# A change to a kernel

A Trainium2 kernel in raw Bass. Each change is traced through the code before it is run; then its result is given, and at the end why.

## The inputs

From the reference program:

~~~python
D_MODEL = 1024
BATCH = 1
SEQ = 512
DEPTH = 2
GRID_W = 64
CTX_LEN = 256
EPS = 1e-6
F_MIN = 1e-6
A_HEAD_DIM = 128
A_HEADS = D_MODEL // (2 * A_HEAD_DIM)
A_WIDTH = A_HEADS * A_HEAD_DIM
HGRN_CHUNK = 64
B_GROUPS = 4
B_WIDTH = D_MODEL - A_WIDTH
B_GROUP_DIM = B_WIDTH // B_GROUPS
B_CHUNK = 128
EV_IN = 5 * A_WIDTH + 2 * B_WIDTH
C_WIDTH = D_MODEL // 4
C_GROUPS = 4
C_GROUP_DIM = C_WIDTH // C_GROUPS
MLA_V_DIM = 128
MLA_HEADS = (D_MODEL - C_WIDTH) // MLA_V_DIM
MLA_NOPE = 128
MLA_ROPE = 64
MLA_QK = MLA_NOPE + MLA_ROPE
Q_LORA = 384
KV_LORA = 256
OD_IN = C_WIDTH + Q_LORA + KV_LORA + MLA_ROPE
ROPE_THETA = 10000.0
ATTN_BLOCK = 128
D_FF = 2816
CONV_W = 3
DEPTH_2 = 1
DN_HEADS = 8
DN_DK = 128
DN_DV = 128
DN_QK_WIDTH = DN_HEADS * DN_DK
DN_WIDTH = DN_HEADS * DN_DV
CONV_K = 4
CHUNK = 64
DIL_CONFIGS = ((128, 1), (512, 4), (2048, 16))
HEADS_PER_GROUP = 4
ATTN_HEADS = HEADS_PER_GROUP * len(DIL_CONFIGS)
ATTN_HEAD_DIM = 64
N_IN = sum(IN_SPLITS)
def setup_inputs(seed=0):
    out = dict(first_inputs(seed))
    for name, value in second_inputs(seed + 1).items():
        if name != "x":
            out[name + "_2"] = value
    return out
def setup_inputs(seed=0):
    import zlib
    import numpy as np
    out = dict(_drawn_inputs(seed))
    spreads = {}
    factors = {'ctx': 6.292,
     'norm_mix_w': 7.522,
     'norm_ffn_w': 6.319,
     'ev_onorm_w': 8.0,
     'ev_vnorm_w': 8.0,
     'ev_bs': 3.466,
     'od_qa_norm_w': 8.0,
     'od_w_qb': 2.769,
     'od_kva_norm_w': 8.0,
     'od_q_norm_w': 8.0,
     'od_k_norm_w': 8.0,
     'ffn_conv_b': 8.0,
     'norm_w_2': 7.359,
     'ada_b_2': 8.0,
     'a_log_2': 2.986,
     'dn_norm_w_2': 8.0,
     'final_norm_w_2': 2.781}
    for name, (base, spread) in spreads.items():
        noise = np.random.default_rng([zlib.crc32(name.encode()), seed]).standard_normal(out[name].shape)
        drawn = base * np.exp(spread * noise) if base else spread * noise
        out[name] = jnp.asarray(drawn.astype(out[name].dtype))
    for name, factor in factors.items():
        out[name] = (out[name] * factor).astype(out[name].dtype)
    return out
~~~

## The kernel

This version passes the check below. Parts that the changes do not touch are left out, as marked.

~~~python
import concourse.bass as bass
from concourse import mybir
from contextlib import ExitStack
import itertools
F32 = mybir.dt.float32
F32R = mybir.dt.float32r
ALU = mybir.AluOpType
ACT = mybir.ActivationFunctionType
AX = mybir.AxisListType
P = 128
D = 1024
DT = D // P
CTX = 256
LAT = 512
TOK = CTX + LAT
# ... lines 16 to 27 left out
        self.raw = self.keep("w_raw", [P, 2, RING_W])
# ... lines 29 to 32 left out
        self.hi_done = ctx.enter_context(nc.semaphore("w_hi_done"))
        self.lo_done = ctx.enter_context(nc.semaphore("w_lo_done"))
        self.tiles = 0
# ... lines 36 to 39 left out
    def log_and_exp(self):
        self.nc.scalar.preload_act_table_set("natural_log_exp_and_others")
# ... lines 42 to 44 left out
    def signals(self, stage, names):
        new = [self.nc.alloc_semaphore(f"{stage}_{n}") for n in names.split()]
        self.current = self.current + new
        return new
# ... lines 49 to 67 left out
    def __init__(self, K, c, name, w_t, w_first, first, n, rows, scratch, bias, mod, buffers=None):
        nc = self.nc = K.nc
        self.w_t, self.w_first, self.first, self.n = w_t, w_first, first, n
        self.rows, self.scratch, self.bias, self.mod = rows, scratch, bias, mod
        self.vecs = rows.shape[1]
        self.raw, self.sum = buffers if buffers is not None else (
            c.enter_context(nc.sbuf_tensor(f"{name}_side_raw", [P, 2, D], F32)),
            c.enter_context(nc.sbuf_tensor(f"{name}_side_sum", [P, 2, self.vecs], F32)))
        loaded0, loaded1, self.summed, self.biased = K.signals(
            name, "side_loaded0 side_loaded1 side_summed side_biased")
        self.loaded = [loaded0, loaded1]
    @staticmethod
    def plan(start, n, tiles, phase=0):
# ... lines 81 to 106 left out
        self.K, self.hi, self.lo, self.x, self.segs, self.scales, self.waits = K, hi, lo, x, segs, scales, waits
        self.first = [self.PAIR + a - segs[0][0] for a, b, scale, shift in segs]
        self.pair_at = [0] + ([self.PAIR + TOK] if len(segs) > 1 else [])
        self.one_more, self.ready, self.shift_hi, self.hi_done, self.lo_done = K.signals(
            name, "one_more scale_ready shift_hi hi_done lo_done")
# ... lines 112 to 115 left out
        pair, last, half = self.PAIR, self.first[-1], T // 2
# ... lines 117 to 149 left out
    def lower(self, dve, f, i):
        nc = self.K.nc
        if i == 0:
            dve.wait_ge(self.ready, len(self.scales))
            dve.wait_ge(self.shift_hi, 1)
            for at, shift in self.shifts():
                nc.vector.tensor_tensor(self.lo[:, :, at], shift, self.hi[:, :, at].bitcast(F32), ALU.subtract)
        dve.wait_ge(self.hi_done, i + 1)
        for first, (a, b, scale, shift) in zip(self.first, self.segs):
            last = nc.vector.scalar_tensor_tensor(
                out=self.lo[:, i, first:first + b - a], in0=self.x[:, i, a:b], scalar=scale[:, i:i + 1],
                in1=self.hi[:, i, first:first + b - a].bitcast(F32), op0=ALU.mult, op1=ALU.subtract)
        last.then_inc(self.lo_done, 1)
class Flow:
    def __init__(self, K, c, name, w, n, kt, rhs_hi, rhs_lo, t0, T, on_act, on_dve, nxt, extra="", side=None,
# ... lines 165 to 167 left out
        self.K, self.name, self.w, self.n, self.kt, self.T, self.t0 = K, name, w, n, kt, T, t0
        self.nxt, self.side, self.rms_of, self.after, self.parts = nxt, side, rms_of, after, parts
        self.hi, self.lo = ([t[:, k, :] for k in range(kt)] if not isinstance(t, list) else t
                            for t in (rhs_hi, rhs_lo))
        self.on_act, self.on_dve, self.split_turn, self.ready = on_act, on_dve, split_turn, ready
        self.given_acc, self.scaled, self.makes, self.low_on_pool = acc, scaled, makes, low_on_pool
# ... lines 174 to 182 left out
        self.mm_done, self.free, self.more = names[0], names[1:a + 1], names[a + 1:]
        if rms_of is not None:
            self.square = square if square is not None else c.enter_context(
                nc.sbuf_tensor(f"{name}_square", [P, 3, T], F32))
            self.rms_ps = (rms_ps if rms_ps is not None else c.enter_context(
                nc.psum_tensor(f"{name}_rms_ps", [P, 1024], F32)))[:, 1024 - T:1024]
# ... lines 189 to 195 left out
        self.sequence, self.ahead = [(i, k) for i in range(n) for k in range(kt)], ({}, None)
# ... lines 197 to 199 left out
        K.split_ahead = self.then
# ... lines 201 to 207 left out
        at = self.T if self.scaled.pair_last(self.T) else 0
# ... lines 209 to 241 left out
        K, n = self.K, self.n
# ... lines 243 to 251 left out
        K, nc = self.K, self.K.nc
        def split(i):
            if i >= self.n + self.then:
                return
            g, width = self.tile(i)
            act.wait_ge(K.w_loaded[g % 2], 16 * (g // 2 + 1))
            for wait in self.matmuls_done(i - 2):
                act.wait_ge(*wait)
            nc.scalar.activation(K.whi[:, g % 2, 0:width], K.raw[:, g % 2, 0:width], ACT.Copy).then_inc(K.hi_done, 1)
# ... lines 261 to 289 left out
        K, nc = self.K, self.K.nc
        def split(i):
            if i >= self.n + self.then:
                return
            g, width = self.tile(i)
            pool.wait_ge(K.hi_done, g + 1)
            for wait in self.matmuls_done(i - 2):
                pool.wait_ge(*wait)
            nc.gpsimd.tensor_tensor(K.wlo[:, g % 2, 0:width], K.raw[:, g % 2, 0:width],
                                    K.whi[:, g % 2, 0:width].bitcast(F32), ALU.subtract).then_inc(K.lo_done, 1)
# ... lines 300 to 302 left out
        K, nc = self.K, self.K.nc
        def split(i):
            if self.low_on_pool or i >= self.n + self.then:
                return
            g, width = self.tile(i)
            dve.wait_ge(K.hi_done, g + 1)
            for wait in self.matmuls_done(i - 2):
                dve.wait_ge(*wait)
            nc.vector.tensor_tensor(K.wlo[:, g % 2, 0:width], K.raw[:, g % 2, 0:width],
                                    K.whi[:, g % 2, 0:width].bitcast(F32), ALU.subtract).then_inc(K.lo_done, 1)
# ... lines 313 to 332 left out
        for turn in range(self.kt):
# ... lines 334 to 343 left out
        K, nc = self.K, self.K.nc
# ... lines 345 to 377 left out
        at_piece, ahead = self.ahead
# ... lines 379 to 405 left out
def product(K, name, w, n, kt, rhs_hi, rhs_lo, t0, T, on_act, on_dve, nxt, extra="", side=None, rms_of=None,
            busy=0):
# ... lines 408 to 410 left out
        unread = c.enter_context(nc.psum_tensor(f"{name}_unread", [P, 512], F32))[:, 0:P] if busy else None
# ... lines 412 to 430 left out
def copy_out(K, dst, func, others=()):
    def take(act, f, i):
        act.wait_ge(f.mm_done, i + 1)
        f.took(K.nc.scalar.activation(dst[:, i, :], f.out(i), others[i] if i in others else func), i)
# ... lines 435 to 444 left out
def model_norm(K, name, x, t0, T, mods, hi=None, lo=None, plain=None, work=None,
               rows=None, given=True):
    nc = K.nc
    Q = 2
    pieces = [(s, s + Q) for s in range(0, DT, Q)]
    with ExitStack() as c:
# ... lines 451 to 453 left out
        ps = c.enter_context(nc.psum_tensor(f"{name}_ps", [P, 1024], F32))
        squared, total, logged, rooted, scaled, hi_done, rows_in = K.signals(
            name, "squared total logged rooted scaled hi_done rows_in")
        banks = [(1024 - T, T - LAT), (512, LAT)] if T > LAT else [(512, T)]
        with K.block() as block:
# ... lines 459 to 495 left out
            def _(dve):
# ... lines 497 to 499 left out
                def lower(s):
                    a, b = pieces[s]
                    dve.wait_ge(hi_done, s + 1)
                    for k in range(a, b):
                        for f, t, scale, shift in mods:
                            nc.vector.scalar_tensor_tensor(out=lo[:, k, f:t], in0=work[:, k, f:t],
                                                           scalar=shift[:, k:k + 1],
                                                           in1=hi[:, k, f:t].bitcast(F32),
                                                           op0=ALU.add, op1=ALU.subtract)
                for s, (a, b) in enumerate(pieces):
# ... lines 510 to 514 left out
                    last.then_inc(scaled, 1)
# ... lines 516 to 519 left out
def shifted(g, act, dst, i, signal):
    act.wait_ge(*g.freed(i))
    cols = [(0, CTX, 0), (CTX, TOK, 1)] if g.T > LAT else [(0, LAT, 1)]
    for a, b, v in cols:
        last = g.K.nc.scalar.activation(dst[:, a:b], dst[:, a:b], ACT.Identity, bias=g.K.shift[:, i % 2, v:v + 1])
    last.then_inc(signal, 1)
def times_roots(g, dve, dst, i):
    K, nc = g.K, g.K.nc
# ... lines 528 to 532 left out
def rooted_copy(dst):
    def take(dve, g, i):
        if i >= 2:
            dve.wait_ge(g.more[0], i - 1)
        times_roots(g, dve, dst[:, i, :], i)
# ... lines 538 to 540 left out
class Normed:
    def __init__(self, K, name, hi, lo, work, x, a, b, scale, shift, roots, plan):
        self.K, self.hi, self.lo, self.work, self.x, self.a, self.b = K, hi, lo, work, x, a, b
# ... lines 544 to 560 left out
    def lower(self, dve, g, i):
        for k in self.plan[i - 1] if i else []:
            dve.wait_ge(self.hi_out, k + 1)
            self.K.nc.vector.scalar_tensor_tensor(
                out=self.lo[:, k, :], in0=self.work[:, k % 2, :], scalar=self.shift[:, k:k + 1],
                in1=self.hi[:, k, :].bitcast(F32), op0=ALU.add, op1=ALU.subtract).then_inc(self.lo_out, 1)
class FeedForward:
    def __init__(self, K, c, name, x, t0, T, scaled, w_up, w_down, conv_w, conv_b, gates, nxt, acc, first,
                 hid_hi, hid_lo, pairs, side, plans, makes, square, rms_ps, normed=None):
        self.K, self.T, self.conv_w, self.conv_b = K, T, conv_w, conv_b
# ... lines 571 to 580 left out
        for f in range(2):
# ... lines 582 to 586 left out
            for m, (a, b) in enumerate(parts):
# ... lines 588 to 594 left out
                up = Flow(K, c, f"{name}_up{f}{m}", w_half[a * P:b * P, :], b - a, DT,
# ... lines 596 to 598 left out
                          side=(side, plan) if any(plan) else None,
                          acc=acc, after=prev, then=2, scaled=scaled if by_roots else None,
                          split_turn=1 if last else 0,
                          ready=[[(scaled.lo_done if by_roots else normed.lo_out, k + 1)] for k in range(DT)])
# ... lines 603 to 606 left out
            down = Flow(K, c, f"{name}_down{f}", w_half_down, DT, FH, hid_hi, hid_lo,
# ... lines 608 to 611 left out
                        ready=[[done[k]] for k in range(FH)])
# ... lines 613 to 676 left out
    def hidden(self, dve, g, i):
# ... lines 678 to 682 left out
        cols = [(0, CTX, 0), (CTX, TOK, 1)] if self.T > LAT else [(0, LAT, 1)]
# ... lines 684 to 703 left out
    def at(self, n, offset, shape, dt=F32):
        return self.nc.alloc_sbuf_tensor_at(f"{self.name}_{n}", shape, dt, offset=self.base + offset)
A_HEADS = 4
B_GROUPS = 4
# ... lines 708 to 711 left out
class Bounds:
# ... lines 713 to 715 left out
        self.up, self.e_done, self.p_inv, self.p_done, self.lb_done, self.ready = K.signals(
            "gf", "logits_up e_done p_inv p_done lb_done one_minus")
# ... lines 718 to 722 left out
    def dve(self, dve):
# ... lines 724 to 727 left out
        nc.vector.tensor_tensor(lb[:, 2, :], lb[:, 1, :], lb[:, 2, :], ALU.mult).then_inc(self.p_done, 1)
        dve.wait_ge(self.p_done, 1)
        nc.vector.tensor_tensor(lb[:, 3, :], lb[:, 2, :], lb[:, 2, :], ALU.subtract).then_inc(self.lb_done, 1)
        dve.wait_ge(self.lb_done, 1)
# ... lines 732 to 737 stand in the diff
        self.K, self.A, self.x, self.cols, self.mod, self.scale = K, A, x, cols, mod, scale
        self.c, self.bias, self.norm_w = col("c"), col("ada_b0"), col("norm_mix0")
        self.h_hi, self.h_lo, self.raw, self.square, self.weights, self.rows = h_hi, h_lo, raw, square, weights, rows
        self.rms_ps, self.row_ps, self.turn_ps, self.row = rms_ps, row_ps, turn_ps, row
        G = self.GROUPS
        self.x_in = K.signals("st", " ".join(f"x_in{m}" for m in range(G)))
# ... lines 744 to 752 stand in the diff
        K, A = self.K, self.A
        def ada(g, pieces=range(4)):
            for m in pieces:
                sp.dma_start(self.raw[g][m], A["ada0"][g * P:(g + 1) * P, m * D:(m + 1) * D]).then_inc(
                    self.ada_in[g][m], 16)
# ... lines 758 to 770 stand in the diff
    def act(self, act):
        K, nc, x = self.K, self.nc, self.x
        def square(i):
# ... lines 774 to 777 left out
            nc.scalar.activation(self.square[:, 1 + i % 2 if i else 0, :], x[:, i, :], ACT.Square).then_inc(
                self.squared, 1)
        def copy(g):
# ... lines 781 to 787 stand in the diff
        def upper(k):
            act.wait_ge(self.scaled, k + 1)
            for a, b, v in self.segs:
                last = nc.scalar.activation(self.h_hi[:, k, a:b], x[:, k, a:b], ACT.Identity,
                                            bias=self.mod[:, k, v:v + 1])
# ... lines 793 to 814 stand in the diff
        nc.scalar.activation(self.rows[0], self.rows[0], ACT.Silu).then_inc(self.rows_done, 1)
    def dve(self, dve):
# ... lines 817 to 822 stand in the diff
                dve.wait_ge(self.added, i - 1)
            nc.vector.tensor_tensor(self.square[:, 0, :], self.square[:, 0, :], self.square[:, 1 + i % 2, :],
# ... lines 825 to 833 stand in the diff
            for v in range(2):
                nc.vector.scalar_tensor_tensor(
                    out=self.scale[:, v, 2 * g:2 * g + 2], in0=mod[:, DT + 2 * g:DT + 2 * g + 2, v], scalar=1.0,
                    in1=self.norm_w[:, 2 * g:2 * g + 2], op0=ALU.add, op1=ALU.mult).then_inc(self.ready, 1)
        def times(k):
            dve.wait_ge(self.ready, 2 * (k // 2) + 2)
# ... lines 840 to 843 left out
            last.then_inc(self.scaled, 1)
        def lower(k):
            dve.wait_ge(self.modded, 2 * (k // 2) + 2)
            dve.wait_ge(self.hi_done, k + 1)
            for a, b, v in self.segs:
                last = nc.vector.scalar_tensor_tensor(out=self.h_lo[:, k, a:b], in0=x[:, k, a:b],
                                                      scalar=mod[:, k, v:v + 1], in1=self.h_hi[:, k, a:b].bitcast(F32),
                                                      op0=ALU.add, op1=ALU.subtract)
            last.then_inc(self.lo_done, 1)
        def split(g):
            dve.wait_ge(K.hi_done, g + 1)
            nc.vector.tensor_tensor(K.wlo[:, g, 0:D], K.raw[:, g, 0:D], K.whi[:, g, 0:D].bitcast(F32),
                                    ALU.subtract).then_inc(K.lo_done, 1)
        for g in range(self.GROUPS):
            modulate(g)
            if g == 0:
# ... lines 860 to 888 stand in the diff
                pe.wait_ge(self.added, DT - 2)
            else:
                pe.wait_ge(self.squared, DT)
            for at, width in ((0, CTX), (CTX, LAT)):
                last = nc.tensor.matmul(self.rms_ps[:, at:at + width], K.ones[:, :],
                                        self.square[:, 0 if first else 1 + (DT - 1) % 2, at:at + width],
                                        start=first, stop=not first)
            if not first:
# ... lines 897 to 913 stand in the diff
    n_chunks = TOK // CHUNK
    with ExitStack() as c:
        bounds = Bounds(K, c, lb_cols)
# ... lines 917 to 925 stand in the diff
            dst, func = ((q, ACT.Silu), (v, ACT.Copy), (z, ACT.Sigmoid), (z, ACT.Sigmoid))[i // H]
            f.took(nc.scalar.activation(dst[:, i - H * min(i // H, 2), :], f.out(i), func), i)
            if i == 0:
                bounds.act(act)
        def forget(dve, f, i):
# ... lines 931 to 938 left out
            if m == 0:
                dve.wait_ge(bounds.ready, 1)
            nc.vector.tensor_scalar(z[:, m, :], z[:, m, :], bounds.lb[:, 4, m:m + 1], bounds.lb[:, 3, m:m + 1],
# ... lines 942 to 949 stand in the diff
            for n in range(n_chunks):
                if n == 0:
                    for i in range(2 * H - 2, 2 * H):
                        pe.wait_ge(*flow.freed(i))
                if n >= 2:
                    pe.wait_ge(v_back, n - 1)
                for h in range(H):
                    last = nc.tensor.transpose(ps_t[n % 2][:, h * P:(h + 1) * P],
                                               v[:, h, n * CHUNK:(n + 1) * CHUNK], K.ident[:, :])
                last.then_inc(turned, 1)
                yield
                yield
        def turn_act(act):
            for n in range(n_chunks):
                yield
                act.wait_ge(turned, n + 1)
# ... lines 966 to 968 left out
        order = merged(even(flow.slots, 0, flow.slots),
                       even(2 * n_chunks, (2 * H + 1) * DT, (4 * H - 1) * DT))
        with K.block() as block:
            @block.sync
            def _(sp):
                start.sp(sp)
# ... lines 975 to 981 stand in the diff
                start.act(act)
                weave(order, flow.act(act), turn_act(act))
# ... lines 984 to 990 stand in the diff
                start.pe(pe)
                weave(order, flow.pe(pe), turn_pe(pe))
                K.keep_busy(unread, 10)
class Recurrence:
    def __init__(self, K, c, q, v, z, masks, masks_in, work, taken):
        nc = self.nc = K.nc
        self.K, self.q, self.v, self.z, self.masks_in = K, q, v, z, masks_in
        H = A_HEADS
# ... lines 999 to 1012 left out
        bank = [c.enter_context(nc.psum_tensor(f"gl_bank{m}", [P, 512], F32)) for m in range(4)]
# ... lines 1014 to 1054 left out
    def dve(self, dve):
        nc, H, NL, W = self.nc, A_HEADS, self.NL, self.W
# ... lines 1057 to 1067 left out
        def sums(n):
# ... lines 1069 to 1074 left out
            last.then_inc(self.summed, 1)
# ... lines 1076 to 1084 left out
        def base_and_ends(n):
            d = n % 2
            dve.wait_ge(self.summed, n + 1)
# ... lines 1088 to 1163 left out
    def act(self, act):
# ... lines 1165 to 1187 left out
        def take(n):
            if self.earlier(n) is not None:
                return
            act.wait_ge(self.o_done, n + 1)
            nc.scalar.activation(self.of_z(n), self.heads(self.ps_o[:, :]), ACT.Copy).then_inc(self.o_taken, 1)
        yield from self.turns({0: [(1, grow_base)], 1: [(1, grow)], 4: [(0, take), (3, log)],
                               6: [(1, keys_back)]})
    def pe(self, pe):
        nc, H, NL = self.nc, A_HEADS, self.NL
# ... lines 1197 to 1225 left out
        def score(n, l):
            d, size = n % 2, JOINED[l]
            late, _ = self.late(d, size)
            row = self.rel[d][:, l, :]
# ... lines 1230 to 1254 left out
class ChunkMix:
    HALF = TOK // 2
    TURNS = 12
    def __init__(self, K, c, ws_in, bs_in, weights, out, work, taken):
        nc = self.nc = K.nc
        self.K, self.out, self.weights, self.ws_in, self.bs_in = K, out, weights, ws_in, bs_in
        W = B_GROUPS * CHUNK
# ... lines 1262 to 1268 left out
        self.ps = c.enter_context(nc.psum_tensor("cm_ps", [P, 512], F32))
# ... lines 1270 to 1291 left out
        at, _, width = f.banks[part]
# ... lines 1293 to 1306 left out
    def act(self, act, f):
        nc, K, H = self.nc, self.K, self.HALF
        for g in range(B_GROUPS):
# ... lines 1310 to 1326 left out
            for a in range(2):
                yield
                act.wait_ge(self.turned, 2 * g + a + 1)
                nc.scalar.activation(self.half(self.vt, a), self.ps[:, 0:H], ACT.Copy).then_inc(self.vt_in, 1)
# ... lines 1331 to 1335 left out
    def pe(self, pe):
        nc, K, H = self.nc, self.K, self.HALF
        n = H // CHUNK
        for g in range(B_GROUPS):
            cols = slice(g * P, (g + 1) * P)
            for a in range(2):
# ... lines 1342 to 1348 left out
                nc.tensor.matmul(self.ps[:, 0:H], K.ones[:, :], self.half(self.sq, a), start=True,
                                 stop=True).then_inc(self.summed, 1)
# ... lines 1351 to 1353 left out
            for a in range(2):
# ... lines 1355 to 1364 left out
                last.then_inc(self.turned, 1)
# ... lines 1366 to 1379 left out
        nc, H = self.nc, self.HALF
# ... lines 1381 to 1388 left out
def recurrence_and_mix(K, A, h_hi, h_lo, q, v, z, y_mlp, weights, x, g, nxt):
    nc = K.nc
    with ExitStack() as c:
        W = A_HEADS * CHUNK
        rest = c.enter_context(nc.sbuf_tensor("ev_rest", [P, 17, W], F32))
        rows = x[:, :, :].rearrange("p a t -> p (a t)").rearrange("p (r w) -> p r w", w=W)
        free = {"x": rows, "rest": rest[:, :, :]}
        at = {"x": 0, "rest": 0}
# ... lines 1397 to 1404 left out
        acc = [c.enter_context(nc.psum_tensor(f"uv_acc{j}", [P, 512], F32)) for j in range(3)]
        flow = Flow(K, c, "uv", A["ev_uv"], 2 * B_GROUPS, DT, h_hi, h_lo, 0, TOK,
# ... lines 1407 to 1448 left out
class GatedReadout:
# ... lines 1450 to 1452 left out
        self.K, self.o, self.weights, self.y_mlp, self.x, self.x_in, self.x_back = K, o, weights, y_mlp, x, x_in, x_back
        self.sq, self.roots, self.hi, self.lo = sq, roots, hi, lo
        self.ps = None
# ... lines 1456 to 1458 left out
    def ready(self):
        return [[(self.o_split, k + 1)] for k in range(A_HEADS)] + [[(self.mlp_split, k + 1)] for k in range(B_GROUPS)]
    def sequence(self, tiles):
        H = A_HEADS
        mlp = [(0, H), (0, H + 1), (1, H), (1, H + 1), (0, H + 2), (1, H + 2), (0, H + 3), (1, H + 3)]
        heads = [(0, 0), (0, 1), (1, 0), (0, 2), (1, 1), (0, 3), (1, 2), (1, 3)]
        return mlp + heads + [(i, k) for i in range(2, tiles) for k in range(DT)]
# ... lines 1466 to 1471 left out
    def dve(self, dve):
        nc, H, o = self.nc, A_HEADS, self.o
# ... lines 1474 to 1479 left out
        def lower(h):
            dve.wait_ge(self.hi_done, h + 1)
            nc.vector.tensor_tensor(self.lo[h], o[:, h, :], self.hi[h].bitcast(F32),
                                    ALU.subtract).then_inc(self.o_split, 1)
# ... lines 1484 to 1507 left out
    def act(self, act):
        nc, H, o = self.nc, A_HEADS, self.o
# ... lines 1510 to 1512 left out
        def upper(h):
            act.wait_ge(self.gated, h + 1)
            nc.scalar.activation(self.hi[h], o[:, h, :], ACT.Copy).then_inc(self.hi_done, 1)
# ... lines 1516 to 1540 left out
    def ahead(self):
        return {0: [0, 1], 2: [2], 5: [3]}
def layer0(K, nc, A, x, x_back, col, cols, mods, mod0, scale1, y_hi, y_lo):
    E = Arena(nc, "st")
# ... lines 1545 to 1548 left out
    with ExitStack() as even_:
        def ev(n, shape, dt=F32, where=even_):
            return where.enter_context(nc.sbuf_tensor("ev_" + n, shape, dt))
        H = A_HEADS
        q, y_mlp = ev("q", [P, H, TOK]), ev("y_mlp", [P, B_GROUPS, TOK])
        with ExitStack() as hctx:
            ev("between", [P, H_SHIFT], F32, hctx)
            h_hi, h_lo = ev("h_hi", [P, DT, TOK], F32R, hctx), ev("h_lo", [P, DT, TOK], F32R, hctx)
            with ExitStack() as ac:
                v, z = ev("v", [P, H, TOK], F32, ac), ev("z", [P, 2 * H, TOK], F32, ac)
# ... lines 1559 to 1565 stand in the diff
                                     [raw[4 * g:4 * g + 4] for g in range(Start.GROUPS)], square,
                                     (A["ev_qvz"], DT), (rows[:, 0:2, :], A["c_rows"]), rms_ps, row_ps, turn_ps,
                                     row[:, :])
                    n_rows = 48 - MOD0_FIRST
                    side = Side(K, rc, "qvz", A["ada0_t"], MOD0_FIRST, MOD0_FIRST, n_rows, rows[:, 0:2, :],
                                rows[:, 2, :], col("ada_b0"), mod0)
                    even_projections(K, A["ev_qvz"], h_hi, h_lo, q, v, z, col("lb"),
                                     (side, Side.plan(0, n_rows, 4 * H - 1) + [[]]), (A["ev_uv"], DT), make_start)
# ... lines 1574 to 1576 left out
def middle(K, nc, A, x, x_back, o, y_mlp, col, mods, mods1, mod1, scale1, scale2, E, y_hi, y_lo, od):
# ... lines 1578 to 1580 left out
    h_hi, h_lo = (E.at(f"h_{part}", m * DT * 4 * Scaled.columns(TOK), [P, DT, Scaled.columns(TOK)], F32R)
                  for m, part in enumerate(("hi", "lo")))
    pairs = E.at("pairs", E.PAIRS, [P, 3, TOK])
    rows, scratch = E.at("rows", E.ROWS, [P, 2, D]), E.at("scratch", E.ROWS + 8 * D, [P, D])
    raw, sums = E.at("side_raw", E.ROWS + 12 * D, [P, 2, D]), E.at("side_sum", E.ROWS + 20 * D, [P, 2, 2])
    K.shift = E.at("shift", E.ROWS + 20 * D + 32, [P, 2, 2])
    sq = E.at("sq", E.HID, [P, 2, 3, TOK])
    both = [(0, CTX, 1), (CTX, TOK, 0)]
    with ExitStack() as c:
        acc = [c.enter_context(nc.psum_tensor(f"mid_acc{j}", [P, 1024], F32)) for j in range(2)]
        rms_ps = c.enter_context(nc.psum_tensor("mid_rms_ps", [P, 1024], F32))
        side = Side(K, c, "f0", A["ada1_t"], 0, 0, 48, rows[:, :, :], scratch[:, :], col("ada_b1"), mod1,
                    (raw, sums))
        rows_in, rows_done = K.signals("f0", "rows_in rows_done")
# ... lines 1595 to 1602 left out
        def rows_silu(act, f, i):
            if i == 3:
                act.wait_ge(rows_in, 16)
                nc.scalar.activation(rows[:, :, :], rows[:, :, :], ACT.Silu).then_inc(rows_done, 1)
# ... lines 1607 to 1609 left out
        def rows_wait(dve, f, i):
            if i == 6:
                dve.wait_ge(rows_done, 1)
        eo = Flow(K, c, "eo", A["ev_out"], DT, DT, y_hi, y_lo, 0, TOK, [(3, rows_silu)],
                  [(0, back_wait)] + add_gated(K, x, [(0, CTX, mods(2, 1)), (CTX, TOK, mods(2, 0))], 0)
                  + [(3, rows_wait)],
# ... lines 1616 to 1618 left out
        eo.sequence, eo.ahead = r.sequence(DT), (r.ahead(), r.sums)
# ... lines 1620 to 1624 left out
        ready = [[(s1.lo_done, k + 1)] for k in range(DT)]
# ... lines 1626 to 1640 left out
        r.ps = [norms.ps, rms_ps]
        t8, t11, t8l = 8.6, 11.8, 5.75
        flows = [(eo, t8)] + list(zip(ff.flows, (t8, t11, t8, t11))) + [(f1, t8l), (f2, t8)]
        at, times = 0.0, []
# ... lines 1645 to 1677 left out
        self.at, self.width = {}, 0
# ... lines 1679 to 1684 left out
COLUMNS = Columns([
# ... lines 1686 to 1700 left out
def program(nc, A, out, taps):
    with ExitStack() as ctx:
        K = Core(nc, ctx)
        K.ident = K.keep("ident", [P, P])
        K.ones = K.keep("ones", [P, P])
        K.ones64 = K.keep("ones64", [P, P])
        K.eps = K.keep("eps", [P, 1])
        cols = K.keep("cols", [P, COLUMNS.width])
# ... lines 1709 to 1719 left out
        E = Arena(nc, "mid")
# ... lines 1721 to 1726 left out
        od, at = {}, end
# ... lines 1728 to 1736 left out
class Norms:
    TURNS = 3
    def __init__(self, K, name, parts_after=1):
        self.K, self.nc, self.name, self.parts_after = K, K.nc, name, parts_after
        (self.squared, self.total, self.logged, self.rooted, self.normed, self.hi_done, self.split) = K.signals(
            name, "squared total logged rooted normed hi_done split")
    def begin(self, c, jobs, sq, roots):
        self.jobs, self.sq, self.roots = jobs, sq, roots
        self.ps = c.enter_context(self.nc.psum_tensor(f"{self.name}_ps", [P, 1024], F32))
# ... lines 1746 to 1752 left out
    def at(self, j):
        T = self.width(j)
        return [(1024 - T, T - LAT), (512, LAT)] if T > LAT else [(512, T)]
    def dve(self, dve):
        nc, n = self.nc, len(self.jobs)
        for j in range(n + 2):
            made = j - 1 - self.parts_after
            if 0 <= made < n and self.jobs[made][5]:
                dve.wait_ge(self.hi_done, self.parts_by[made])
                hi, lo = self.jobs[made][5]
                for m, tile in enumerate(self.jobs[made][0]):
                    nc.vector.tensor_tensor(lo[m], tile, hi[m].bitcast(F32), ALU.subtract).then_inc(self.split, 1)
            if j < n:
                tiles, weights, ones, scale, waits, parts, _ = self.jobs[j]
# ... lines 1767 to 1783 left out
    def pe(self, pe):
        nc, n = self.nc, len(self.jobs)
        for j in range(n + 2):
            yield
            if j < n:
                tiles, weights, ones, scale, waits, parts, _ = self.jobs[j]
# ... lines 1790 to 1792 left out
                T = self.width(j)
# ... lines 1794 to 1802 left out
    def act(self, act):
        nc, n = self.nc, len(self.jobs)
        for j in range(n + 2):
            yield
            yield
            if j < n:
                T = self.width(j)
# ... lines 1810 to 1832 left out
        self.loaded, self.by_channel, self.taken, self.done, self.hi_done, self.lo_done = K.signals(
            "ft", "loaded by_channel taken done hi_done lo_done")
# ... lines 1835 to 1886 left out
class Rotate:
    TURNS = 3
    def __init__(self, K, c, jobs, table, swap):
# ... lines 1890 to 1893 left out
        self.other = c.enter_context(nc.sbuf_tensor("ro_other", [P, LAT], F32))
# ... lines 1895 to 1937 left out
    def take(self, act, i, p):
        m = i * self.parts + p
        act.wait_ge(self.mm_done, m + 1)
        if m == 0:
            act.wait_ge(*self.dst_free)
        self.took(self.K.nc.scalar.activation(self.dst(p, i), self.out(m)[:, 0:self.width], ACT.Copy), m)
# ... lines 1944 to 1995 left out
        def turn(u):
            pe.wait_ge(self.normed, u + 1)
            if u:
                pe.wait_ge(self.pt_in, u)
            for k in range(NK):
                last = nc.tensor.transpose(self.ps_t[:, k * P:(k + 1) * P], self.probs[:, u % 2, k * P:(k + 1) * P],
                                           self.K.ident[:, :])
            last.then_inc(self.turned, 1)
# ... lines 2004 to 2040 left out
        def lower(h):
            dve.wait_ge(self.hi_done, h + 1)
            nc.vector.tensor_tensor(self.lo[:, h, :], self.ps_o[h % 2][:, :], self.hi[:, h, :].bitcast(F32),
                                    ALU.subtract).then_inc(self.lo_done, 1)
# ... lines 2045 to 2079 left out
def layer1(K, nc, A, x, col, mods, scale2, od, y_hi, y_lo):
    with ExitStack() as odd:
        def sb(n, shape, dt=F32, where=odd):
            return where.enter_context(nc.sbuf_tensor("od_s_" + n, shape, dt))
# ... lines 2084 to 2283 left out
        def lower(k):
            dve.wait_ge(self.hi_done, k + 1)
            nc.vector.scalar_tensor_tensor(out=self.lo[:, k, :], in0=self.work[:, k, :], scalar=self.shift[:, k:k + 1],
                                           in1=self.hi[:, k, :].bitcast(F32), op0=ALU.add,
                                           op1=ALU.subtract).then_inc(self.lo_done, 1)
# ... lines 2289 to 2324 left out
    def take(self, act, f, i):
        conv3 = f.more[3]
        act.wait_ge(f.mm_done, i + 1)
        if i == 0:
            f.took(self.nc.scalar.activation(self.ab, f.out(i), ACT.Copy), i)
            return
        if i > self.HEADS:
            f.took(self.nc.scalar.activation(self.z_first, f.out(i), ACT.Copy), i)
            return
        if i >= 3:
            act.wait_ge(conv3, i - 2)
        elif i == 1:
            act.wait_ge(self.padded, 1)
        f.took(self.nc.scalar.activation(self.src[:, i % 2, 3:3 + LAT], f.out(i), ACT.Copy), i)
# ... lines 2339 to 2741 left out
                def rows(G, s):
                    if s == 0:
                        return
                    if s > 1:
                        act.wait_ge(grow_full[G], s - 1)
                    nc.scalar.activation(g_rows[G], per_head(decay(G, s)), ACT.Copy).then_inc(rows_in[G], 1)
# ... lines 2748 to 2807 left out
                def lower(G, s):
                    dve.wait_ge(low_exp[G], s + 1)
                    dve.wait_ge(kk_full[G], s + 1)
                    for h in range(GH):
                        last = nc.vector.scalar_tensor_tensor(
                            out=low[:, G, hc(h)], in0=low[:, G, hc(h)], scalar=beta(G, s)[:, h:h + 1],
                            in1=bank[G][2][:, hc(h)], op0=ALU.mult, op1=ALU.mult)
                    last.then_inc(low_made[G], 1)
                    if G == 0 and s == 0:
                        dve.wait_ge(cleared, 1)
                        nc.vector.memset(b_out.rearrange("p r t -> p (r t)")[:, 0:BLOCK * BLOCK:BLOCK + 1],
                                         1.0).then_inc(cleared, 1)
                        dve.wait_ge(ecol_done, 1)
                        nc.vector.scalar_tensor_tensor(out=bcol[:, :, :], in0=by_token[:, :, H:2 * H], scalar=-1.0,
                                                       in1=ecol[:, 0, :, :], op0=ALU.mult,
                                                       op1=ALU.mult).then_inc(bcol_done, 1)
# ... lines 2824 to 3407 left out
        def lower(m):
            dve.wait_ge(self.hi_out, m + 1)
            nc.vector.tensor_tensor(self.lo[:, m, :], self.o[:, m, :], self.hi[:, m, :].bitcast(F32),
                                    ALU.subtract).then_inc(self.lo_done, 1)
# ... lines 3412 to 3649 left out
            def lower(dve, g, i):
                used, summed_up, in_upper, in_lower = g.more
                dve.wait_ge(in_upper, i + 1)
                nc.vector.tensor_tensor(m_lo[:, i, :], ya[:, i, :], m_hi[:, i, :].bitcast(F32),
                                        ALU.subtract).then_inc(in_lower, 1)
# ... lines 3655 to 3833 left out
~~~

## The check

Each version is built for the chip and then run in the instruction-level simulator with its race detector on. The run must end, and the outputs must be finite and agree with the reference within bounds. A version can fail by a data race, a semaphore race, a deadlock, NaN or inf, wrong values, a read of memory that it has not written, or a refusal by the build. The simulator fills memory that was never written with NaN and refuses most reads of bytes that still belong to an earlier tile. The race detector takes semaphore waits and drains, with what follows from them, as order. Queue order serves between TensorE's matmuls and transposes, except in the row-tile case below; on another engine it does not order a compute instruction's write after an earlier compute instruction's read, whatever the distance. It also counts as data races, when nothing orders them, two engines on one PSUM bank and 32-partition quadrant, reads included; two matmuls from different row tiles of one tiling mode into one bank and quadrant; and two Pool instructions in which different Q7 cores both read or both write the same 16 partitions, the cores being counted from each operand's start partition. A wait on an engine's compute instruction covers its earlier compute instructions. Most reads of SBUF or PSUM bytes last written under another tensor's name are refused, padding included.

## Change 1, to the kernel above

~~~diff
--- before.py
+++ after.py
@@ -732,6 +732,7 @@
         nc.vector.tensor_scalar(lb[:, 4, :], lb[:, 3, :], -1.0, 1.0, ALU.mult, ALU.add).then_inc(self.ready, 1)
 class Start:
     GROUPS = DT // 2
+    HALVES = (slice(0, 2), slice(64, 66))
     def __init__(self, K, A, x, col, cols, mod, scale, h_hi, h_lo, raw, square, weights, rows, rms_ps, row_ps, turn_ps,
                  row):
         self.nc = K.nc
@@ -744,9 +745,9 @@
         self.ada_in = [K.signals("st", " ".join(f"ada_in{g}_{m}" for m in range(4))) for g in range(G)]
         (self.cols_in, self.ident_in, self.rest_in, self.rows_in, self.silu_done, self.ones_set, self.squared, self.added,
          self.total, self.logged, self.rooted, self.summed, self.copied, self.turned, self.modded, self.ready,
-         self.scaled, self.hi_done, self.lo_done, self.rows_done) = K.signals(
+         self.scaled, self.hi_done, self.lo_done, self.rows_done, self.row_zeroed) = K.signals(
             "st", "cols_in ident_in rest_in rows_in silu_done ones_set squared added total logged rooted summed copied "
-            "turned modded ready scaled hi_done lo_done rows_done")
+            "turned modded ready scaled hi_done lo_done rows_done row_zeroed")
         self.segs = [(0, CTX, 1), (CTX, TOK, 0)]
         K.split_ahead = 2
     def sp(self, sp):
@@ -758,13 +759,12 @@
         sp.dma_start(self.cols, A["cols"]).then_inc(self.cols_in, 16)
         sp.dma_start(K.ident[:, :], A["ident"]).then_inc(self.ident_in, 16)
         for m in range(self.GROUPS):
-            ada(0, [m])
             sp.dma_start(self.x[:, 2 * m:2 * m + 2, :], A["x"][:, 2 * m:2 * m + 2, :]).then_inc(self.x_in[m], 16)
-        ada(1)
-        ada(2)
+        ada(0)
         for g in range(2):
             K.load_weights(sp, *self.weights, g, g)
-            ada(3, [2 * g, 2 * g + 1])
+        for g in range(1, self.GROUPS):
+            ada(g)
         sp.dma_start(self.rows[0], self.rows[1]).then_inc(self.rows_in, 16)
         sp.dma_start(K.ones64[:, :], A["ones64"]).then_inc(self.rest_in, 16)
         sp.wait_ge(self.rest_in, 16)
@@ -781,7 +781,11 @@
             act.wait_ge(self.summed, g + 1)
             if g:
                 act.wait_ge(self.turned, g)
-            nc.scalar.activation(self.row, self.row_ps[g % 2], ACT.Copy).then_inc(self.copied, 1)
+            if g == 0:
+                act.wait_ge(self.row_zeroed, 1)
+            for half in self.HALVES:
+                last = nc.scalar.activation(self.row[half, :], self.row_ps[g % 2][half, :], ACT.Copy)
+            last.then_inc(self.copied, 1)
         def split(g):
             act.wait_ge(K.w_loaded[g], 16)
             nc.scalar.activation(K.whi[:, g, 0:D], K.raw[:, g, 0:D], ACT.Copy).then_inc(K.hi_done, 1)
@@ -793,22 +797,21 @@
             last.then_inc(self.hi_done, 1)
         act.wait_ge(self.cols_in, 16)
         nc.scalar.activation(self.c, self.c, ACT.Silu).then_inc(self.silu_done, 1)
+        K.log_and_exp()
         for i in range(DT):
-            if i == DT - 2:
-                copy(0)
             square(i)
         rstd = K.rstd[:, :]
         act.wait_ge(self.total, 1)
         act.wait_ge(self.ones_set, 2)
-        K.log_and_exp()
         nc.scalar.activation(rstd, self.rms_ps, ACT.Ln, bias=K.eps[:, 0:1], scale=1.0 / D).then_inc(self.logged, 1)
         act.wait_ge(self.logged, 1)
         nc.scalar.activation(rstd, rstd, ACT.Exp, scale=-0.5).then_inc(self.rooted, 1)
+        copy(0)
+        for g in range(2):
+            split(g)
         for g in range(self.GROUPS):
             for k in (2 * g, 2 * g + 1):
                 upper(k)
-            if g in (1, 2):
-                split(g - 1)
             if g + 1 < self.GROUPS:
                 copy(g + 1)
         act.wait_ge(self.rows_in, 16)
@@ -817,6 +820,7 @@
         K, nc, x, mod = self.K, self.nc, self.x, self.mod
         nc.vector.memset(K.ones[:, :], 1.0).then_inc(self.ones_set, 1)
         nc.vector.memset(K.eps[:, :], EPS).then_inc(self.ones_set, 1)
+        nc.vector.memset(self.row, 0.0).then_inc(self.row_zeroed, 1)
         for i in range(1, DT - 1):
             dve.wait_ge(self.squared, i + 1)
             if i >= 2:
@@ -825,9 +829,9 @@
                                     ALU.add).then_inc(self.added, 1)
         def modulate(g):
             dve.wait_ge(self.turned, g + 1)
-            ps = self.turn_ps[g % 2].rearrange("p (m v) -> p m v", v=2)
-            for m, at in enumerate((DT + 2 * g, 2 * g)):
-                nc.vector.tensor_tensor(mod[:, at:at + 2, :], ps[:, 2 * m:2 * m + 2, :],
+            ps = self.turn_ps[g % 2].rearrange("p (m c) -> p m c", m=2)
+            for half, at in zip(self.HALVES, (DT + 2 * g, 2 * g)):
+                nc.vector.tensor_tensor(mod[:, at:at + 2, :], ps[:, :, half],
                                         self.bias[:, at:at + 2].unsqueeze(2).to_broadcast([P, 2, 2]),
                                         ALU.add).then_inc(self.modded, 1)
             dve.wait_ge(self.modded, 2 * g + 1)
@@ -860,29 +864,45 @@
                 dve.wait_ge(self.rooted, 1)
             times(2 * g)
             times(2 * g + 1)
-            lower(2 * g)
-            lower(2 * g + 1)
-            if g in (1, 2):
-                split(g - 1)
+            for k in (2 * g, 2 * g + 1):
+                lower(k)
+                if g == 0:
+                    split(k)
+    def rows_of(self, pe, g, pieces):
+        c = self.c.rearrange("p (k v) -> p k v", v=2)
+        for k in pieces:
+            if k % 2 == 0:
+                pe.wait_ge(self.ada_in[g][k // 2], 16)
+            for m, half in enumerate(self.HALVES):
+                at = (k % 2) * 512 + m * 256
+                last = self.nc.tensor.matmul(self.row_ps[g % 2][half, :], c[:, k, :],
+                                             self.raw[g][k // 2][:, at:at + 256], start=(k == 0), stop=(k == DT - 1))
+        if DT - 1 in pieces:
+            last.then_inc(self.summed, 1)
+    def turn_rows(self, pe, g):
+        pe.wait_ge(self.copied, g + 1)
+        if g >= 2:
+            pe.wait_ge(self.modded, 2 * g - 2)
+        if g == 0:
+            pe.wait_ge(self.row_zeroed, 1)
+        for m in range(2):
+            cols = slice(m * P, (m + 1) * P)
+            last = self.nc.tensor.transpose(self.turn_ps[g % 2][:, cols], self.row[:, cols], self.K.ident[:, :])
+        last.then_inc(self.turned, 1)
+    def sequence(self, tiles):
+        begin = [(0, 0), (1, 0), (0, 1), (1, 1), (0, 2), (1, 2), (0, 3), (1, 3), (0, 4), (0, 5), (1, 4), (0, 6), (0, 7),
+                 (1, 5), (1, 6), (1, 7)]
+        return begin + [(i, k) for i in range(2, tiles) for k in range(DT)]
+    def ahead(self):
+        return {2: [(2, 0, DT)], 3: [(2, DT, DT)], 4: [(3, 0, 4)], 5: [(3, 4, DT)], 6: [(3, DT, DT)]}
+    def rows_ahead(self, pe, piece):
+        g, a, b = piece
+        if a < b:
+            self.rows_of(pe, g, range(a, b))
+        else:
+            self.turn_rows(pe, g)
     def pe(self, pe):
         K, nc = self.K, self.nc
-        c = self.c.rearrange("p (k v) -> p k v", v=2)
-        def rows(g, pieces):
-            for k in pieces:
-                if k % 2 == 0:
-                    pe.wait_ge(self.ada_in[g][k // 2], 16)
-                last = nc.tensor.matmul(self.row_ps[g % 2], c[:, k, :], self.raw[g][k // 2][:, (k % 2) * 512:(k % 2 + 1) * 512],
-                                        start=(k == 0), stop=(k == DT - 1))
-            if DT - 1 in pieces:
-                last.then_inc(self.summed, 1)
-        def turn(g):
-            pe.wait_ge(self.copied, g + 1)
-            if g >= 2:
-                pe.wait_ge(self.modded, 2 * g - 2)
-            for m in range(4):
-                last = nc.tensor.transpose(self.turn_ps[g % 2][:, 2 * m:2 * m + 2], self.row[:, m * P:(m + 1) * P],
-                                           K.ident[0:2, 0:2])
-            last.then_inc(self.turned, 1)
         def sum_squares(first):
             if first:
                 pe.wait_ge(self.ones_set, 2)
@@ -897,17 +917,11 @@
                 last.then_inc(self.total, 1)
         pe.wait_ge(self.silu_done, 1)
         pe.wait_ge(self.ident_in, 16)
-        rows(0, range(DT))
-        rows(1, range(2))
         sum_squares(True)
         sum_squares(False)
-        turn(0)
-        rows(1, range(2, DT))
-        for g in range(2, self.GROUPS):
-            rows(g, range(2))
-            turn(g - 1)
-            rows(g, range(2, DT))
-        turn(self.GROUPS - 1)
+        for g in range(2):
+            self.rows_of(pe, g, range(DT))
+            self.turn_rows(pe, g)
 def even_projections(K, w, h_hi, h_lo, q, v, z, lb_cols, side, nxt, make_start):
     nc = K.nc
     H = A_HEADS
@@ -917,9 +931,9 @@
         acc = [c.enter_context(nc.psum_tensor(f"qvz_acc{j}", [P, 1024], F32)) for j in range(2)]
         pj = c.enter_context(nc.psum_tensor("pj_ps", [P, 1024], F32))
         turn = [c.enter_context(nc.psum_tensor(f"st_turn{j}", [P, 512], F32)) for j in range(2)]
-        turn_ps, unread = [t[:, 0:8] for t in turn], turn[0][:, P:2 * P]
+        turn_ps, unread = [t[:, 0:256] for t in turn], turn[0][:, P:2 * P]
         ps_t = [pj[:, 0:512], pj[:, 512:1024]]
-        start = make_start(rms_ps=pj[:, 256:1024], row_ps=[acc[1][0:2, 0:512], acc[1][0:2, 512:1024]], turn_ps=turn_ps)
+        start = make_start(rms_ps=pj[:, 256:1024], row_ps=[t[:, 256:512] for t in turn], turn_ps=turn_ps)
         scaled, floored, turned, v_back = K.signals("pj", "scaled floored turned v_back")
         def take(act, f, i):
             act.wait_ge(f.mm_done, i + 1)
@@ -942,8 +956,19 @@
                                     ALU.mult, ALU.add).then_inc(scaled, 1)
             dve.wait_ge(scaled, m + 1)
             nc.vector.tensor_scalar(z[:, m, :], z[:, m, :], F_MIN, None, ALU.max).then_inc(floored, 1)
-        flow = Flow(K, c, "qvz", w, 4 * H, DT, h_hi, h_lo, 0, TOK, [(0, take)], [(1, forget)], nxt, side=side,
+        def rows_wait(dve, f, i):
+            if i == 0:
+                dve.wait_ge(start.rows_done, 1)
+        def first_take(act, f, i):
+            if i == 0:
+                take(act, f, i)
+        def later_take(act, f, i):
+            if i:
+                take(act, f, i)
+        flow = Flow(K, c, "qvz", w, 4 * H, DT, h_hi, h_lo, 0, TOK, [(0, later_take), (2, first_take)],
+                    [(1, forget), (3, rows_wait)], nxt, side=side,
                     acc=acc, ready=[[(start.lo_done, k + 1)] for k in range(DT)])
+        flow.sequence, flow.ahead = start.sequence(4 * H), (start.ahead(), start.rows_ahead)
         def tile_of(n):
             return v[:, :, n * CHUNK:(n + 1) * CHUNK]
         def turn_pe(pe):
@@ -975,7 +1000,7 @@
                 weave([], flow.sp(sp))
             @block.gpsimd
             def _(pool):
-                pool.wait_ge(start.ada_in[1][3], 16)
+                pool.wait_ge(start.ada_in[3][3], 16)
                 side[0].pool(pool)
             @block.scalar
             def _(act):
@@ -984,7 +1009,6 @@
             @block.vector
             def _(dve):
                 start.dve(dve)
-                dve.wait_ge(start.rows_done, 1)
                 weave([], flow.dve(dve))
             @block.tensor
             def _(pe):
@@ -1559,7 +1583,7 @@
                 with ExitStack() as rc:
                     rows = ev("rows", [P, 3, D], F32, rc)
                     ada_c = ev("ada_c", [P, D], F32, rc)
-                    row = ev("ada_row", [2, 512], F32, rc)
+                    row = ev("ada_row", [P, 256], F32, rc)
                     raw = [ada_a[:, m, :] for m in range(6)] + [ada_b[:, m, :] for m in range(9)] + [ada_c[:, :]]
                     def make_start(rms_ps, row_ps, turn_ps):
                         return Start(K, A, x, col, cols[:, :], mod0, scale1, h_hi, h_lo,
~~~

### Trace

1. Diff in order.
   - Start gains `HALVES` (partitions 0:2 and 64:66) and semaphore `row_zeroed`.
   - `sp` issues x, then ada 0, two weight tiles, ada 1 to 3, rows.
   - ACT `copy` moves two halves of `row_ps` into `row`. `log_and_exp` moves up. `copy(0)` and both splits now follow the Exp.
   - DVE clears `row`. `modulate` reads `ps[:, :, half]`. The splits follow `lower(0)` and `lower(1)`.
   - PE has `rows_of`, `turn_rows`, a custom `sequence` and `ahead`.
   - `row_ps` becomes `turn[j][:, 256:512]` and `turn_ps` becomes `turn[j][:, 0:256]`, one bank per j.
   - Flow takes `rows_wait`, `first_take` and `later_take`. Pool waits on `ada_in[3][3]`. `ada_row` becomes [P, 256], 1024 bytes in place of 2048.

2. Are the indices right? For k, half m reads `at = (k % 2) * 512 + m * 256`, so the old 512 columns split into blocks 0,1 (partitions 0:2) and blocks 2,3 (partitions 64:66). The transpose of block b puts half 0 at turn columns b*128+0..1 and half 1 at b*128+64..65. The view "p (m c)" with m=2, sliced by half, is [P, 2, 2] as (block, v). Half 0 goes to `DT + 2g` and half 1 to `2g`, as the old m pairs did. Values agree.

3. Are the operands legal? Output `row_ps[...][64:66, :]` starts at partition 64, a column tile start; K is 128, so the row tile is the same for both halves. 256 fp32 columns fit the bank. The ACT copies start at 0 and 64 on both sides. The transpose is [128,128] fp32 with the whole identity, into PSUM. The modulate ops have one PSUM tensor input. Closed.

4. Who writes the unused partitions of `row`? A full transpose reads every partition. `memset(self.row, 0.0)` fills all 128. `copy(0)` waits `row_zeroed` before overwriting, and `turn_rows(0)` waits it too. Later copies rewrite only the halves, after `turned >= g`, so the PE read of the previous row has finished. Only written partitions of `row_ps` are read.

5. Do accumulation bits survive the shared bank? By the Trainium skill's PSUM page, a starting matmul clears the bank on the quadrants it writes. Half 0 touches quadrant 0 and half 1 quadrant 2, so neither start disturbs the other. `rows_of(3)` is cut at k=4 by flow matmuls, but these write `acc`, and `turn_rows(2)`, bank `turn[0]`, was issued before. Nothing else writes `turn[1]` between the two portions. A transpose in the same bank comes only after the row sum has been copied out. Closed.

6. Can PE write a turn bank while ACT or DVE reads it? `turn_rows(0)` waits `copied` 1, so copy(0) has left bank 0. Then DVE reads bank 0 in modulate(0) while PE writes bank 1 in rows_of(1). copy(1) waits `summed` 2 and `turn_rows(1)` waits `copied` 2.
   - `rows_of(2)` writes bank 0 at position 2. Earlier positions (0,0) and (1,0) have passed `lo_done` 1, and `lower(0)` follows modulate(0) on DVE with a wait on `modded` 2. Bank 0 is free.
   - `rows_of(3)` writes bank 1 at position 4. The position 4 wait itself might come after the ahead work, so it is not relied on. `turn_rows(2)` at position 3 waits `copied` 3; copy(2) follows upper(3), which waits `scaled` 4, which follows modulate(1) on DVE. Bank 1 is free.
   - copy(2) reads bank 0 after `summed` 3, while DVE can only be past modulate(0). copy(3) reads bank 1 after upper(5), hence after `scaled` 6. Closed.
   - `turn_rows(3)` waits `copied` 4 and `modded` 4.

7. `unread` is `turn[0][:, 128:256]`, now inside `turn_ps[0]`. The printed `keep_busy` comes after the flow, whose (0,7) needs `lo_done` 8, later than modulate(2) and modulate(3). No live data is lost.

8. Is there a cycle? PE start: sum of squares, rows 0, turn 0 (needs copy(0), after Exp, after `total`), rows 1, turn 1 (needs copy(1), after upper 0,1, after times 0,1, after turned 1). ACT passes both splits first, needing only the weight DMAs. DVE passes modulate(0), times, lower(0), split(0), lower(1), split(1), so matmul (1,0) has its tile without needing PE beyond its start. Position 3 turn(2) needs uppers 2,3, which need turned 2. Position 6 turn(3) needs `copied` 4, after uppers 4,5 and modulate(2), which needs turned 3 from position 3. Position 8, (0,4), needs modulate(2), and (0,6) at position 11 needs modulate(3), after turned 4 from position 6. ACT's copy(3) needs `summed` 4, issued at position 5. Every dependency points backwards.

9. Does the sequence cover all? Tile 0 has k 0..7 by position 12, tile 1 by 15; each (0,k) precedes (1,k), and tile order of completion is 0 then 1. `mm_done` counts remain in tile order. `first_take` at 2 still takes tile 0 within its turn range, before tile 2 needs its accumulator back. `take` writes q[:, 0] only after position 12, when all ada rows have been read by PE.

10. The removed DVE wait on `rows_done` becomes `rows_wait` at turn 3 of tile 0. Might the side product read `rows` before turn 3? The side placement in Flow.dve is left out; the printed `eo` flow uses the same turn 3 for its own `rows_wait`. ACT's Silu on rows waits on nothing from that DVE wait, so no deadlock follows. Where the arena puts `ada_a` and `ada_b` is left out as well; PE's last read of raw[3] still precedes turned 4 and so lower(6), as before.

11. Activation table: Square, Copy and Identity are fillers in every set by the Trainium skill's ScalarE page, and Ln and Exp share the preloaded one. The Silu calls stand before and after. Closed.

12. No fault was found in the printed lines. The riskiest new access is the `rows_of(3)` write into the bank that modulate(1) reads, closed by `turn_rows(2)` waiting on `copied` 3. The unseen side turn keeps some doubt. The forecast is a pass.

Verdict before the run: it passes the check (chance of passing: 76 in 100).

### Result

The version passed the check. It also gave the right result on a Trainium2 chip.

## Why change 1 passed

A near version failed with a data race:

~~~text
PsumBankConflict: PSUM bank conflict (core 0): PE WRITE(st_turn0) and the earlier PE WRITE(st_turn0) both use PSUM bank 6, partitions 0-31, and nothing orders them: the earlier instruction is PE instruction #22 and engine PE is only synchronized with PE instructions through #20. PSUM collision: two Tensor Engine matmuls from different row tiles (stationary operands at SBUF partitions 0 and 64, tiling mode 32x128) write the same PSUM bank quadrant (partitions 0-127 and 0-127) without ordering. The PE array runs different row tiles of one tiling mode concurrently; on trn2 this is NRT error 1004 (PSUM_COLLISION) at 4 or more fp32 columns per matmul and silently wrong sums at 1-2 columns.
[cut]
~~~

From that version to this one (the hunks that bear on the fault; one other is left out):

~~~diff
--- before.py
+++ after.py
@@ -782,4 +782,6 @@
             if g:
                 act.wait_ge(self.turned, g)
+            if g == 0:
+                act.wait_ge(self.row_zeroed, 1)
             for half in self.HALVES:
                 last = nc.scalar.activation(self.row[half, :], self.row_ps[g % 2][half, :], ACT.Copy)
@@ -819,4 +821,5 @@
         nc.vector.memset(K.ones[:, :], 1.0).then_inc(self.ones_set, 1)
         nc.vector.memset(K.eps[:, :], EPS).then_inc(self.ones_set, 1)
+        nc.vector.memset(self.row, 0.0).then_inc(self.row_zeroed, 1)
         for i in range(1, DT - 1):
             dve.wait_ge(self.squared, i + 1)
@@ -827,7 +830,7 @@
         def modulate(g):
             dve.wait_ge(self.turned, g + 1)
-            ps = self.turn_ps[g % 2].rearrange("p (m v) -> p m v", v=2)
-            for m, at in enumerate((DT + 2 * g, 2 * g)):
-                nc.vector.tensor_tensor(mod[:, at:at + 2, :], ps[:, 2 * m:2 * m + 2, :],
+            ps = self.turn_ps[g % 2].rearrange("p (m c) -> p m c", m=2)
+            for half, at in zip(self.HALVES, (DT + 2 * g, 2 * g)):
+                nc.vector.tensor_tensor(mod[:, at:at + 2, :], ps[:, :, half],
                                         self.bias[:, at:at + 2].unsqueeze(2).to_broadcast([P, 2, 2]),
                                         ALU.add).then_inc(self.modded, 1)
@@ -881,8 +884,9 @@
         if g >= 2:
             pe.wait_ge(self.modded, 2 * g - 2)
-        for m in range(4):
-            half = self.HALVES[m // 2]
-            last = self.nc.tensor.transpose(self.turn_ps[g % 2][:, 2 * m:2 * m + 2],
-                                            self.row[half, (m % 2) * P:(m % 2 + 1) * P], self.K.ident[half, half])
+        if g == 0:
+            pe.wait_ge(self.row_zeroed, 1)
+        for m in range(2):
+            cols = slice(m * P, (m + 1) * P)
+            last = self.nc.tensor.transpose(self.turn_ps[g % 2][:, cols], self.row[:, cols], self.K.ident[:, :])
         last.then_inc(self.turned, 1)
     def sequence(self, tiles):
@@ -928,5 +932,5 @@
         pj = c.enter_context(nc.psum_tensor("pj_ps", [P, 1024], F32))
         turn = [c.enter_context(nc.psum_tensor(f"st_turn{j}", [P, 512], F32)) for j in range(2)]
-        turn_ps, unread = [t[:, 0:8] for t in turn], turn[0][:, P:2 * P]
+        turn_ps, unread = [t[:, 0:256] for t in turn], turn[0][:, P:2 * P]
         ps_t = [pj[:, 0:512], pj[:, 512:1024]]
         start = make_start(rms_ps=pj[:, 256:1024], row_ps=[t[:, 256:512] for t in turn], turn_ps=turn_ps)
~~~

The place most easily broken is the group of transposes in `turn_rows`. The ada rows now lie at partitions 0:2 and 64:66 of `row`.

The near version transposed `self.row[half, ...]` against `self.K.ident[half, half]`. For m = 0, 1 the stationary operand started at partition 0, and for m = 2, 3 at partition 64. All four wrote one `turn_ps` tile, so one bank. The message names exactly this: `st_turn0`, bank 6, stationary partitions 0 and 64, tiling mode 32x128. The instructions are likely the m = 1 and m = 2 transposes, which the message does not name.

The deciding rule is in the message, the check and the Trainium skill's PSUM page: different row tiles of one tiling mode may not write one bank and quadrant at the same time.

The passing version uses `self.row[:, cols]` with `self.K.ident[:, :]`. Both transposes span all 128 partitions and have a single row tile, so queue order serves.

The full height also reads the partitions outside the halves. `nc.vector.memset(self.row, 0.0)` writes them, and both `copy(0)` and `turn_rows(0)` wait for `row_zeroed`. Outputs are now 128 columns each, hence `t[:, 0:256]` and the `ps[:, :, half]` read.

The row matmuls in `rows_of` also contract over 128 partitions. Their halves differ in output partitions, not in row tile.

The trace in hindsight. Step 3 carries the result: full-height [128,128] transposes. Step 3 applied the row-tile test to `rows_of` only ("the row tile is the same for both halves"). Step 12 named the `rows_of(3)` write as riskiest, so the real risk was closed only by implication.

Step 11 is false in "Square, Copy and Identity are fillers in every set by the Trainium skill's ScalarE page": the page's examples of fillers are relu, copy, identity and abs, and Square is not among them.

Steps 9 and 10 rested partly on left-out Flow and arena lines. The result settles the side-turn doubt of step 10 for this version. The recounted positions, semaphore values and bytes hold.

To carry over. When small operands are moved to partitions 0 and 64 and then transposed or multiplied into one PSUM bank, check the start partition of each stationary operand. If the transposes are made full height instead, check who writes the remaining partitions first.
